# A change to a kernel

A Trainium2 kernel in raw Bass. Each change is traced through the code before it is run; then its result is given, and at the end why.

## The inputs

From the reference program:

~~~python
D_MODEL = 1024
BATCH = 1
SEQ = 512
DEPTH = 2
CHUNK = 64
Q_BLOCK = 128
MEM_LEN = 256
MLA_HEADS = 8
QK_NOPE_DIM = 64
QK_ROPE_DIM = 32
V_HEAD_DIM = 64
Q_LORA_RANK = 256
KV_LORA_RANK = 256
MLA_WIDTH = MLA_HEADS * V_HEAD_DIM
CONV_WIDTH = D_MODEL - MLA_WIDTH
CONV_TAPS = 31
IN_COLS = Q_LORA_RANK + KV_LORA_RANK + QK_ROPE_DIM + 2 * CONV_WIDTH
XA_HEADS = 4
XA_HEAD_DIM = D_MODEL // XA_HEADS
FFN_HIDDEN = ((8 * D_MODEL + 3 * 256 - 1) // (3 * 256)) * 256
ALPHA = (2.0 * DEPTH) ** 0.25
BETA = (8.0 * DEPTH) ** -0.25
ROPE_BASE = 10000.0
LN_EPS = 1e-5
RMS_EPS = 1e-6
DEPTH_2 = 1
HEAD_DIM = 64
ATTN_PAIRS = ((128, 1), (512, 4), (2048, 16))
ATTN_GROUPS = 3
ATTN_HEADS_PER_GROUP = 8
ATTN_BLOCK = 64
ROPE_THETA = 10000.0
RET_HEADS = 8
RET_QK_DIM = 64
RET_V_DIM = 128
RET_CHUNK = 128
MOE_GROUPS = 8
MOE_EXPERTS_PER_GROUP = 8
MOE_N_EXPERTS = MOE_GROUPS * MOE_EXPERTS_PER_GROUP
MOE_TOP_K = 2
MOE_HIDDEN = 512
MOE_BLOCK = 128
NORM_EPS = 1e-6
def setup_inputs(seed=0):
    out = dict(first_inputs(seed))
    for name, value in second_inputs(seed + 1).items():
        if name != "x":
            out[name + "_2"] = value
    return out
def setup_inputs(seed=0):
    import zlib
    import numpy as np
    out = dict(_drawn_inputs(seed))
    spreads = {}
    factors = {'mix_b_in': 4.368,
     'mla_q_norm': 8.0,
     'mla_kv_norm': 8.0,
     'conv_dw_b': 3.391,
     'conv_norm_g': 4.239,
     'conv_norm_b': 5.552,
     'norm_mix_w_2': 2.918,
     'b_branch_gate_2': 8.0,
     'ret_gn_w_2': 5.31,
     'norm_moe_w_2': 2.952,
     'moe_b_group_2': 6.906,
     'moe_b_expert_2': 7.187,
     'norm_final_w_2': 2.786}
    for name, (base, spread) in spreads.items():
        noise = np.random.default_rng([zlib.crc32(name.encode()), seed]).standard_normal(out[name].shape)
        drawn = base * np.exp(spread * noise) if base else spread * noise
        out[name] = jnp.asarray(drawn.astype(out[name].dtype))
    for name, factor in factors.items():
        out[name] = (out[name] * factor).astype(out[name].dtype)
    return out
~~~

## The kernel

This version passes the check below. Parts that the changes do not touch are left out, as marked.

~~~python
from contextlib import ExitStack, nullcontext
import numpy as np
import concourse.bass as bass
from concourse import mybir
F32 = mybir.dt.float32
F32R = mybir.dt.float32r
I32 = mybir.dt.int32
BF16 = mybir.dt.bfloat16
F16 = mybir.dt.float16
ALU = mybir.AluOpType
ACT = mybir.ActivationFunctionType
AX = mybir.AxisListType
P = 128
S = 512
NT = S // P
D = 1024
KD = D // P
DEPTH = 2
BANK = 512
MEM = 256
MT = MEM // P
HEADS, NOPE, ROPE, VDIM = 8, 64, 32, 64
# ... lines 23 to 29 left out
XHD = D // XH
# ... lines 31 to 36 left out
AH, AHD, NG = 8, 64, 3
# ... lines 38 to 40 left out
GROUPS, PER_GROUP = 8, 8
EXPERTS = GROUPS * PER_GROUP
EH = 512
CAP = 64
MORE = (2 * S - CAP) // CAP
BLOCKS = EXPERTS + MORE
NEG = -1.0e30
FAR = 1024.0
VCOLS = NG * P
PC_LAYER = 1 + 2 * CT + 4 + CT * TAPS + 3 * CT
PC_KR, PC_UA, PC_UG, PC_QN, PC_W = 0, 1, 1 + CT, 1 + 2 * CT, 5 + 2 * CT
# ... lines 52 to 58 stand in the diff
STAGES = ("setup", "mixer0", "cross0", "ffn0", "mixer1", "cross1", "ffn1", "attention", "retention", "merge",
          "router", "experts", "more", "combine")
LANES = ("tensor", "scalar", "vector", "gpsimd")
class Nothing:
    def then_inc(self, semaphore, by):
        return self
class Lane:
    def __init__(self, net, name, engine):
        self.net, self.name, self.engine = net, name, engine
        self.seen, self.count, self.stage, self.latest, self.cursor = {}, 0, None, (None, 0), 0
    def begin(self, stage):
        self.stage, self.count = stage, 0
    def wait_ge(self, semaphore, value):
        if value and self.seen.get(semaphore, 0) < value:
            self.seen[semaphore] = value
            if self.engine is not None:
                self.engine.wait_ge(self.net.handles[semaphore], value)
    def tick(self, *mark):
        semaphore = f"{self.stage}_{self.name}_done"
        self.count += 1
        self.latest = (semaphore, self.count)
        self.net.note(mark, self.latest)
        return self.net.handles.get(semaphore), 1
# ... lines 82 to 87 left out
    def own(self):
        return self.latest
    def matmul(self, *a, **k):
        return self.engine.matmul(*a, **k) if self.engine is not None else Nothing()
# ... lines 92 to 99 left out
    def tensor_tensor(self, *a, **k):
        return self.engine.tensor_tensor(*a, **k) if self.engine is not None else Nothing()
    def scalar_tensor_tensor(self, *a, **k):
        return self.engine.scalar_tensor_tensor(*a, **k) if self.engine is not None else Nothing()
# ... lines 104 to 128 left out
    def take(self, e, *product):
        n, mark = self.free.pop(0)
        if mark is not None:
            e.wait_ge(*self.net.at(*mark))
        self.net.bank_of[product] = n
        return self.net.psum[n]
    def give(self, product, *mark):
        self.free.append((self.net.bank_of[product], mark))
class Net:
# ... lines 138 to 150 left out
    def at(self, *mark):
        return self.marks.get(mark, (None, 0)) if self.counting else self.marks[mark]
    def bank(self, *product):
        return self.psum[self.bank_of[product]] if product in self.bank_of or not self.counting else self.psum[0]
# ... lines 155 to 166 left out
        at = (self.nc.sbuf_base + 31) // 32 * 32
# ... lines 168 to 171 left out
    def rounded(self, x):
        return bass.AP(self.twins[x.tensor.name], x.offset, x.ap)
# ... lines 174 to 178 left out
        at = self.work_at + 4 * self.taken
# ... lines 180 to 192 left out
    def memory(self):
# ... lines 194 to 196 left out
        self.x_tok = self.sb("x_tok", [P, NT, D])
# ... lines 198 to 202 left out
        self.cols = self.sb("cols", [P, PC_ALL])
        self.gain, self.shift = self.norm_room[:, 0:D], self.norm_room[:, D:2 * D]
        self.stat = self.sb("stat", [P, NT, 2, 6])
        self.mean_var = self.sb("mean_var", [P, NT, 2])
        self.root = self.sb("root", [P, NT, 8])
# ... lines 208 to 215 left out
        self.xT = self.sb_twin("xT", [P, KD, S])
# ... lines 217 to 337 left out
        W = GROUPS + EXPERTS
        carve_from(ret_at)
        self.hn_low, self.hn_high = carve("hn_low", NT, D, twin=True), carve("hn_high", NT, D, twin=True)
# ... lines 341 to 343 left out
        self.tri, self.ones = carve("tri", P), carve("ones", P)
        self.router_w = carve("router_w", KD, W)
        self.router_b = carve("router_b", W)
        self.down8, self.iota64 = carve("down8", 8), carve("iota64", EXPERTS)
        self.logits = carve("logits", NT, W)
# ... lines 349 to 352 left out
        self.both, self.rank, self.wide = (carve(n, NT, EXPERTS) for n in ("both", "rank", "wide"))
        self.local, self.from_far = carve("local", NT, EXPERTS), carve("from_far", EXPERTS)
# ... lines 355 to 361 left out
        self.chosen = [carve(f"chosen{j}", NT, 2, CAP, twin=True) for j in range(2)]
# ... lines 363 to 457 left out
    def add_slot(self, name, slot, *marks):
        self.slots.append((name, slot, marks))
# ... lines 460 to 472 left out
    def split_high(self, e, n):
        before = self.split_rank[n] - 3
# ... lines 475 to 477 left out
        e.activation(self.rounded(self.piece_high(n)), self.piece_flat(n), ACT.Copy).then_inc(*e.tick("high", n))
    def split_low(self, e, n):
# ... lines 480 to 482 left out
        e.tensor_tensor(self.rounded(flat), flat, self.rounded(self.piece_high(n)).bitcast(F32),
                        ALU.subtract).then_inc(*e.tick("split", n))
# ... lines 485 to 516 left out
    def product(self, e, out, lhs, rhs, kt, first=True, last=True):
        for k in range(kt):
# ... lines 519 to 524 left out
            for n, (x, y) in enumerate(terms):
                ins = e.matmul(out, x, y, start=(first and k == 0 and n == 0),
                               stop=(last and k == kt - 1 and n == len(terms) - 1))
        return ins
    def transposes(self, e, bank, blocks, width=P, lo=0):
        for j, block in enumerate(blocks):
            ins = e.transpose(bank[:, j * width:(j + 1) * width], block, self.ident[lo:lo + width, lo:lo + width])
        return ins
# ... lines 533 to 535 left out
        at = slice(half * S // 2, (half + 1) * S // 2)
        return lambda k: (self.xT[:, k, at], self.xT_low[:, k, at])
    def two_by_halves_pe(self, e, n, banks, key, marks):
        for half in range(2):
            for c in range(2):
# ... lines 541 to 544 left out
                ins = self.product(e, banks[c][:, half * S // 2:(half + 1) * S // 2], self.piece_cols(n, c * P, P),
                                   self.x_half(half), KD)
                ins.then_inc(*(e.tick(*marks[c]) if half else e.tick()))
# ... lines 548 to 575 left out
    def load_norm(self, e, key, g, b, *before):
        if before:
            e.wait_ge(*self.at(*before))
        gain, shift = self.norm_params(key)
        e.dma_start(gain[:, :], g.partition_broadcast(P)).then_inc(*e.lands("norm_param_loads", key, "gain"))
        if b is not None:
            e.dma_start(shift[:, :], b.partition_broadcast(P)).then_inc(*e.lands("norm_param_loads", key, "shift"))
    def root_dve(self, e, i, n, var, scale, eps, *mark):
        e.tensor_scalar(self.root[:, i, 0:n], var, scale, eps, ALU.mult, ALU.add).then_inc(*e.tick("arg", *mark))
    def root_pool(self, e, i, n, *mark):
# ... lines 586 to 588 left out
        e.tensor_tensor(r, r, self.power[:, 0:n], ALU.pow).then_inc(*e.tick("root", *mark))
    def out_tile_pe(self, e, key, kt, lhs, lhs_ready, half, k0, n, i):
        rows = self.piece_rows(n)
        last = k0 + rows == kt
        bank = self.psum[self.bank_of[key, half, i]] if k0 else self.banks.take(e, key, half, i)
# ... lines 594 to 596 left out
        self.product(e, bank[:, :], lambda k: lhs(k0 + k, i), self.piece_cols(n, 0, BANK), rows,
                     first=(k0 == 0), last=last).then_inc(*e.tick(key, "sum", half, i, k0))
# ... lines 599 to 634 left out
    def project_out_dve(self, e, key, label, kt, scale, normed, x_from, after=None, begun=0, late=0):
        pieces = 2 * len(range(0, kt, SLOT // BANK))
        first = max(pieces // 2, 3 if normed else 0)
# ... lines 638 to 649 left out
    def norm_dve(self, e, key, i):
        x = self.x_tok[:, i, :]
        gain, shift = self.norm_params(key)
# ... lines 653 to 740 left out
        bank = self.banks.take(e, "q_turn", layer, g)
# ... lines 742 to 749 left out
        bank = self.banks.take(e, "q_swap", layer, g)
# ... lines 751 to 754 left out
    def pair_pe(self, e, layer, h):
        bank = self.banks.take(e, "q", layer, h // 2)
        cols = slice(h * NOPE, (h + 2) * NOPE)
        self.product(e, bank[:, :], lambda k: self.up_q[:, k, cols], lambda k: self.cT[:, k, :], 2).then_inc(
            *e.tick("pe", "q", layer, h // 2))
        bank = self.banks.take(e, "k", layer, h // 2)
# ... lines 761 to 803 left out
    def mixer_pe(self, e, layer):
        e.begin(f"mixer{layer}")
        l, banks, at = layer, self.banks, self.at
# ... lines 807 to 844 left out
        bank = banks.take(e, "kr_swap", l)
# ... lines 846 to 864 left out
        for i in range(NT):
# ... lines 866 to 869 left out
            for k in range(2):
                ins = e.matmul(bank[:, :], self.cT[:, 2 + k, i * P:(i + 1) * P], self.up_kv[:, k, HEADS * NOPE:], start=(k == 0), stop=(k == 1))
# ... lines 872 to 874 left out
        for n in range(len(steps) + 3):
# ... lines 876 to 912 left out
            if 3 <= n:
# ... lines 914 to 917 left out
                bank, row = self.bank("y", l, h // 2), (h % 2) * VDIM
                e.wait_ge(*at("pT", l, n - 3))
                e.wait_ge(*at("v_tok", l, NT - 1))
                for j in range(i + 1):
                    ins = e.matmul(bank[row:row + VDIM, i * P:(i + 1) * P],
# ... lines 923 to 927 left out
        bank = self.banks.take(e, "zT", layer, i)
# ... lines 929 to 933 left out
    def half_keys_pe(self, e, layer, u):
# ... lines 935 to 943 left out
        cols = self.piece_cols(n, c % 2 * P, P)
# ... lines 945 to 950 left out
    def half_values_pe(self, e, layer, u):
# ... lines 952 to 960 left out
        cols = self.piece_cols(n, 0, 2 * P)
        self.product(e, self.bank("mem_v", layer, q, m)[:, 0:2 * P],
                     lambda k: self.memT[:, k0 + k, m * P:(m + 1) * P], lambda k: cols(k0 + k), KD // 2,
                     first=(k0 == 0), last=(k0 > 0)).then_inc(*e.tick("pe", "mem_v", layer, q, m, k0))
# ... lines 965 to 990 left out
        l, at = layer, self.at
# ... lines 992 to 1077 left out
        l, at = layer, self.at
# ... lines 1079 to 1158 left out
        bank = self.bank("zT", layer, i)
# ... lines 1160 to 1197 left out
    def cross_pe(self, e, layer):
        e.begin(f"cross{layer}")
        l, banks, at = layer, self.banks, self.at
# ... lines 1201 to 1212 left out
        for j in range(KD // 2):
            n = self.pe_piece(e, "cross query")
            both = (2 * j, 2 * j + 1)
# ... lines 1216 to 1233 left out
        for n in range(len(steps) + 3):
            if n < len(steps):
# ... lines 1236 to 1241 left out
                for k in range(2):
                    ins = e.matmul(bank[:, 0:MEM], self.qT[:, 2 * h + k, i * P:(i + 1) * P], self.mem_kT[:, 2 * h + k, :],
# ... lines 1244 to 1254 left out
            if 3 <= n and (n - 3) % NT == NT - 1:
                h = (n - 3) // NT
                for v in range(2):
# ... lines 1258 to 1260 left out
                    for m in range(MT):
                        ins = e.matmul(bank[:, :], self.mem_v[:, m, h * XHD + v * P:h * XHD + (v + 1) * P],
# ... lines 1263 to 1275 left out
        l, at, a = layer, self.at, self.a
# ... lines 1277 to 1322 left out
        l, at = layer, self.at
# ... lines 1324 to 1382 left out
    def ffn_pe(self, e, layer):
        e.begin(f"ffn{layer}")
        l, banks = layer, self.banks
        for part, f0, f1 in (("a", 0, FH), ("b", FH, FT)):
            for f in range(f0, f1, 2):
                both = range(f, min(f + 2, f1))
# ... lines 1389 to 1416 left out
        banks = [self.banks.take(e, "a_qk", 0, n) for n in range(2)]
# ... lines 1418 to 1456 left out
    def ffn_act(self, e, layer):
        e.begin(f"ffn{layer}")
        l, at, a = layer, self.at, self.a
        for part, f0, f1 in (("a", 0, FH), ("b", FH, FT)):
            for f in range(f0, f1, 2):
                both = range(f, min(f + 2, f1))
# ... lines 1463 to 1487 left out
    def ffn_dve(self, e, layer):
        e.begin(f"ffn{layer}")
        l, at = layer, self.at
        for part, f0, f1 in (("a", 0, FH), ("b", FH, FT)):
            for f in range(f0, f1, 2):
                both = range(f, min(f + 2, f1))
# ... lines 1494 to 1533 left out
    def square_act(self, e, i, out_row, key, *ready):
        for mark in ready:
            e.wait_ge(*self.at(*mark))
        e.activation(out_row, self.x_tok[:, i, :], ACT.Square, accum_out=self.small[:, 40 + i:41 + i]).then_inc(
            *e.tick(key, "squared", i))
    def rms_dve(self, e, i, out_row, gain, key, loaded, apart=1):
        self.rms_arg_dve(e, i, key)
        self.rms_row_dve(e, i, out_row, gain, key, loaded, apart)
    def rms_arg_dve(self, e, i, key):
        e.wait_ge(*self.at(key, "squared", i))
        self.root_dve(e, i, 1, self.small[:, 40 + i:41 + i], 1.0 / D, RMS_EPS, key, i)
    def rms_row_dve(self, e, i, out_row, gain, key, loaded, apart=1):
        e.wait_ge(*self.at("root", key, i))
        e.wait_ge(*self.at(*loaded))
        x = self.x_tok[:, i, :]
        if apart > 1:
            out_row = out_row.rearrange("p (t a) -> p t a", t=apart)
            x, gain = (v.rearrange("p (a t) -> p t a", t=apart) for v in (x, gain))
        e.scalar_tensor_tensor(out=out_row, in0=x, scalar=self.root[:, i, 0:1], in1=gain,
                               op0=ALU.mult, op1=ALU.mult).then_inc(*e.tick(key, "rms", i))
# ... lines 1554 to 1560 left out
        bank = self.bank("a_qk", pair, n)
# ... lines 1562 to 1577 left out
    def item_pe(self, e, pair, item):
# ... lines 1579 to 1594 left out
        bank, x = self.banks.take(e, "a_v", pair, n), self.x_tile(n)
        for part, piece in enumerate(self.held):
            rows = self.piece_rows(piece)
            e.wait_ge(*self.piece_ready(piece))
            ins = self.product(e, bank[:, 0:VCOLS], lambda k: x(part * rows + k), self.piece_cols(piece, 0, VCOLS), rows,
                               first=(part == 0), last=(part == 1))
            if part == 0 and n == NT - 1:
                ins.then_inc(*e.tick())
                self.release(e, piece)
        ins.then_inc(*e.tick("pe", "a_v", pair, n))
# ... lines 1605 to 1648 left out
    def attention_pe(self, e):
# ... lines 1650 to 1653 left out
        for n in range(len(steps) + 1):
            first, second, others = self.items_beside(n)
# ... lines 1656 to 1676 left out
    def scores_pe(self, e, n, pair, r):
# ... lines 1678 to 1684 left out
        for g in (1, 2):
            for hh, lo in enumerate(heads):
                ins = e.matmul(far[hh][:, (g - 1) * P:g * P], q[lo, g, mine], k_[lo, g, mine], start=True, stop=True)
        ins.then_inc(*e.tick("pe", "a_s", n))
# ... lines 1689 to 1698 left out
        bank = self.banks.take(e, "apT", n, 2)
# ... lines 1700 to 1702 left out
    def results_pe(self, e, n, pair, r):
        v = self.vs[pair % 2]
        bank = self.banks.take(e, "ay", pair) if r == 0 else self.bank("ay", pair)
# ... lines 1706 to 1709 left out
        for j, (g, tile) in enumerate(tiles):
            for hh in range(2):
                lo = hh * AHD
                ins = e.matmul(bank[lo:lo + AHD, r * P:(r + 1) * P], v[:, tile, g * P + lo:g * P + lo + AHD],
                               self.aprobsT[hh][:, j, :], start=(j == 0), stop=(j == 5))
        ins.then_inc(*e.tick("pe", "ay", n))
# ... lines 1716 to 1719 left out
    def attention_act(self, e):
        e.begin("attention")
        a, at = self.a, self.at
# ... lines 1723 to 1729 left out
        for n in range(len(steps) + 1):
            first, second, others = self.items_beside(n)
# ... lines 1732 to 1758 left out
        at = 4 * ((2 * n + hh) % 4)
# ... lines 1760 to 1772 left out
    def attention_dve(self, e):
# ... lines 1774 to 1777 left out
        for n in range(len(steps)):
            first, second, others = self.items_beside(n)
# ... lines 1780 to 1818 left out
    def tokens_by_pe(self, e, label, done):
        for half in range(2):
            for i in range(NT):
                self.banks.take(e, label, half, i)
            for k0 in (0, KD // 2):
                n = self.pe_piece(e, label)
                for i in range(NT):
                    e.wait_ge(*self.piece_ready(n))
                    self.product(e, self.bank(label, half, i)[:, :], lambda k: self.x_tile(i)(k0 + k),
                                 self.piece_cols(n, 0, BANK), KD // 2, first=(k0 == 0), last=(k0 > 0)).then_inc(
# ... lines 1829 to 1834 left out
        bank = self.banks.take(e, "rs", h, j)
# ... lines 1836 to 1841 left out
    def retention_pe(self, e):
        e.begin("retention")
        banks, at = self.banks, self.at
# ... lines 1845 to 1859 left out
        for h in range(RH):
# ... lines 1861 to 1866 left out
            for i in range(NT):
# ... lines 1868 to 1871 left out
                for j in range(NT):
                    ins = e.matmul(bank[:, i * P:(i + 1) * P], self.weigh[(4 * h + j) % 7][:, i * P:(i + 1) * P],
                                   self.v_r[h // 4][:, j, h % 4 * RV:(h % 4 + 1) * RV], start=(j == 0), stop=(j == NT - 1))
                ins.then_inc(*e.tick("pe", "ro", h, i))
# ... lines 1876 to 1880 left out
    def retention_act(self, e):
        e.begin("retention")
        a, at = self.a, self.at
# ... lines 1884 to 1924 left out
        for h in range(RH):
            for i in self.first_turns(h):
                self.rows_to_T_act(e, "y_retT", i, self.y_retT, parts=(0,))
            e.wait_ge(*at("root", "r", h))
            for i in range(NT):
                dst = self.y_ret[:, i, h * RV:(h + 1) * RV]
                e.wait_ge(*at("r_centered", h, i))
                e.activation(dst, dst, ACT.Copy, scale=self.root[:, h % 4, i:i + 1]).then_inc(*e.tick("r_out", h, i))
# ... lines 1933 to 1947 left out
        own = self.table(h)[:, (NT - 1) * P:NT * P]
# ... lines 1949 to 1951 left out
        at = (NT - 1 - j) * P
# ... lines 1953 to 1958 left out
    def retention_dve(self, e):
        e.begin("retention")
        at = self.at
# ... lines 1962 to 1968 left out
        e.tensor_scalar(e_, u_, 1.0, None, ALU.is_equal).then_inc(*e.tick())
# ... lines 1970 to 1981 left out
        e.scalar_tensor_tensor(out=self.lg, in0=d_, scalar=0.0, in1=l_, op0=ALU.min, op1=ALU.subtract).then_inc(
            *e.tick("lg"))
        for half in range(2):
            self.dve_piece(e, "retention gate")
            self.dve_piece(e, "retention gate")
            for i in range(NT):
                dst = self.y_ret[:, i, half * BANK:(half + 1) * BANK]
                e.wait_ge(*at("r_gate", half, i))
                e.wait_ge(*at("ret_norm", "gain"))
                e.tensor_tensor(dst, dst, self.gain[:, half * BANK:(half + 1) * BANK], ALU.mult).then_inc(
# ... lines 1992 to 2023 left out
        for h in range(RH):
# ... lines 2025 to 2037 left out
            rt = self.root[:, h % 4, 0:NT]
# ... lines 2039 to 2042 left out
            for i in range(NT):
                dst = self.y_ret[:, i, h * RV:(h + 1) * RV]
                e.scalar_tensor_tensor(out=dst, in0=bank[:, i * P:(i + 1) * P], scalar=self.mean_var[:, i, 0:1], in1=dst,
                                       op0=ALU.subtract, op1=ALU.mult).then_inc(*e.tick("r_centered", h, i))
# ... lines 2047 to 2050 left out
    def retention_pool(self, e):
        e.begin("retention")
        parts = MORE * CAP // 8
# ... lines 2054 to 2057 left out
        e.dma_start(self.y_slots[EXPERTS * CAP:, :].rearrange("(p r) d -> p r d", r=8),
                    self.shift[0:parts, :].unsqueeze(1).broadcast_to([parts, 8, D])).then_inc(
# ... lines 2060 to 2067 left out
        for h in range(RH):
            rt = self.root[:, h % 4, 0:NT]
            e.wait_ge(*self.at("arg", "r", h))
            e.wait_ge(*e.own())
            e.tensor_tensor(rt, rt, self.power[:, 0:NT], ALU.pow).then_inc(*e.tick("root", "r", h))
# ... lines 2073 to 2076 left out
    def merge_pe(self, e):
        e.begin("merge")
        banks, at = self.banks, self.at
        y_of = {"attention": (lambda k: (self.y_attT[:, k, :], self.y_attT_low[k]), NT, [("ay_split", pair) for pair in range(4)]),
                "retention": (lambda k: (self.y_retT[:, k, :], self.y_retT_low[:, k, :]), KD, self.x_marks("y_retT"))}
        for c0, branch in self.merge_groups():
# ... lines 2083 to 2095 left out
            for c in (c0, c0 + 1):
                bank = banks.take(e, "m_branch", branch, c)
                e.wait_ge(*self.piece_ready(n))
                for mark in ready:
                    e.wait_ge(*at(*mark))
                self.product(e, bank[:, :], self.piece_cols(n, (c - c0) * P, P), y_, kt).then_inc(
                    *e.tick("pe", "m_branch", branch, c))
# ... lines 2103 to 2112 stand in the diff
    def merge_act(self, e):
        e.begin("merge")
        at = self.at
        for c0, branch in self.merge_groups():
            self.act_piece(e, f"{branch}'s gate")
            for c in (c0, c0 + 1):
                at_ = PC_GATE + (KD if branch == "retention" else 0) + c
# ... lines 2120 to 2123 left out
                e.activation(self.merge_gate(c, branch), self.bank("m_gate", branch, c)[:, :], ACT.Sigmoid,
                             bias=self.cols[:, at_:at_ + 1]).then_inc(*e.tick("m_gate", branch, c))
# ... lines 2126 to 2133 left out
        self.load_norm(e, "moe_norm", self.a["norm_moe_w_2"][0], None, "r_gained", 1, NT - 1)
        self.project_out_act(e, "mixer out", KD)
    def merge_dve(self, e):
        e.begin("merge")
        at = self.at
        for c0, branch in self.merge_groups():
# ... lines 2140 to 2150 left out
            if branch == "retention":
                for c in (c0, c0 + 1):
                    low = self.mT_low[:, c, :]
                    b0, b1 = (self.merge_gate(c, b).rearrange("p (r a) -> p r a", r=DIL) for b in ("attention", "retention"))
                    e.wait_ge(*e.own())
                    e.tensor_tensor(low.rearrange("p (a r) -> p r a", r=DIL), b0, b1, ALU.add).then_inc(
                        *e.tick("m_sum", c))
# ... lines 2158 to 2186 stand in the diff
            ins = e.matmul(bank[:, n * EXPERTS:NT * EXPERTS], self.ones, both[:, 0:(NT - n) * EXPERTS], start=False,
# ... lines 2188 to 2204 stand in the diff
        e.begin("router")
# ... lines 2206 to 2227 stand in the diff
        for b in (0, 4):
            e.wait_ge(*self.at("pe", "hnT", i, b))
            e.activation(self.xT[:, b:b + 4, i * P:(i + 1) * P],
                         self.bank("hnT", i, b)[:, :].rearrange("p (j c) -> p j c", j=4), ACT.Copy).then_inc(
                *e.tick("hnT", i, b))
    def router_pool(self, e):
        e.begin("router")
        e.wait_ge(*self.at("m_sum", KD - 1))
        e.wait_ge(*e.own())
        e.memset(self.ones, 1.0).then_inc(*e.tick("ones"))
        for i in range(NT):
            self.root_pool(e, i, 1, "moe_norm", i)
    def first_best(self, e, out, scores, best):
        down = self.down8.unsqueeze(1).broadcast_to([P, NT, 8])
# ... lines 2242 to 2245 left out
        e.tensor_tensor(self.t8, scores, best.unsqueeze(2).broadcast_to([P, NT, 8]), ALU.is_equal).then_inc(*e.tick())
# ... lines 2247 to 2251 left out
        e.tensor_tensor(out, down, top.unsqueeze(2).broadcast_to([P, NT, 8]), ALU.is_equal).then_inc(*e.tick())
    def row(self, x, n):
        return x.unsqueeze(1).broadcast_to([P, NT, n])
    def router_dve(self, e):
        e.begin("router")
        at = self.at
        W = GROUPS + EXPERTS
        logits, oh_g, ohs, wide = self.logits, self.oh_g, self.ohs, self.wide
# ... lines 2260 to 2270 stand in the diff
                        logits[:, :, GROUPS:].rearrange("p i (g e) -> p i e g", g=GROUPS),
                        oh_g.unsqueeze(2).broadcast_to([P, NT, PER_GROUP, GROUPS]), ALU.mult).then_inc(*e.tick())
        s8 = self.s8
        e.wait_ge(*e.own())
        e.tensor_reduce(s8.rearrange("p i e -> p (i e)"), wide.rearrange("p i (e g) -> p (i e) g", e=PER_GROUP), AX.X,
# ... lines 2276 to 2279 left out
        self.first_best(e, ohs[1], s8, m2)
        e.wait_ge(*e.own())
        e.tensor_tensor(self.t8, ohs[0], ohs[1], ALU.add).then_inc(*e.tick())
        e.wait_ge(*e.own())
# ... lines 2284 to 2293 stand in the diff
        gmax, m1, m2, d_ = self.v4[0], self.v4[3], self.v4[4], self.v4[5]
        e.tensor_tensor(self.g8, self.logits[:, :, 0:GROUPS], gmax.unsqueeze(2).broadcast_to([P, NT, 8]),
                        ALU.subtract).then_inc(*e.tick("g8"))
        e.tensor_tensor(d_, m2, m1, ALU.subtract).then_inc(*e.tick("apart"))
        e.tensor_copy(rank.rearrange("p i e -> p (i e)"), self.bank("rank")[:, 0:NT * EXPERTS]).then_inc(
            *e.tick("rank_copied"))
        count = self.bank("count")[:, 0:EXPERTS]
        e.wait_ge(*at("pe", "count"))
        e.tensor_scalar(extra, count, float(CAP), None, ALU.is_gt).then_inc(*e.tick())
        for m in range(2, S // CAP):
            e.wait_ge(*e.own())
            e.scalar_tensor_tensor(out=extra, in0=count, scalar=float(m * CAP), in1=extra, op0=ALU.is_gt,
                                   op1=ALU.add).then_inc(*(e.tick("counted") if m == S // CAP - 1 else e.tick()))
        e.wait_ge(*e.own())
        e.wait_ge(*at("ones"))
        e.tensor_tensor_scan(ends, self.ones[:, 0:EXPERTS], extra, 0.0, ALU.mult, ALU.add).then_inc(*e.tick())
        e.wait_ge(*e.own())
        e.tensor_tensor(self.begins, ends, extra, ALU.subtract).then_inc(*e.tick())
        e.wait_ge(*e.own())
        e.tensor_tensor(self.e15, ends.unsqueeze(1).broadcast_to([P, MORE, EXPERTS]),
                        self.iota64[:, 0:MORE].unsqueeze(2).broadcast_to([P, MORE, EXPERTS]), ALU.is_le).then_inc(*e.tick())
# ... lines 2315 to 2323 left out
        at = self.at
# ... lines 2325 to 2337 left out
    def slots_dve(self, e, n):
# ... lines 2339 to 2341 left out
        e.tensor_tensor(pick.rearrange("p i (g e) -> p i g e", g=GROUPS),
                        self.oh_g.unsqueeze(3).broadcast_to([P, NT, GROUPS, PER_GROUP]),
                        self.ohs[n].unsqueeze(2).broadcast_to([P, NT, GROUPS, PER_GROUP]), ALU.mult).then_inc(*e.tick())
        for out, by in ((rk, self.rank), (ex, self.row(self.iota64, EXPERTS)), (bg, self.row(self.begins, EXPERTS))):
# ... lines 2346 to 2350 left out
        e.tensor_scalar(fl, rk, float(CAP), None, ALU.is_ge).then_inc(*e.tick())
        e.wait_ge(*e.own())
        e.scalar_tensor_tensor(out=bg, in0=bg, scalar=float(EXPERTS - 1), in1=ex, op0=ALU.add,
                               op1=ALU.subtract).then_inc(*e.tick())
# ... lines 2355 to 2359 left out
        e.scalar_tensor_tensor(out=self.slot_f[n], in0=bg, scalar=float(CAP), in1=rk, op0=ALU.mult,
# ... lines 2361 to 2363 left out
    def gather_pe(self, e, q):
        ch = self.chosen[q % 2]
        for half in range(2):
            bank = self.banks.take(e, "rows", q, half)
# ... lines 2368 to 2374 stand in the diff
                                   start=(i == 0 and part == 0), stop=(i == NT - 1 and part == 1))
            ins.then_inc(*e.tick("pe", "rows", q, half))
            self.banks.give(("rows", q, half), "rows", q, half)
    def rows_T_pe(self, e, q):
# ... lines 2379 to 2384 left out
    def hidden_pe(self, e, n, wg, wu):
        bank, x = self.banks.take(e, "hidden", n), self.xeT[n // 2 % 2]
        for half in range(2):
            e.wait_ge(*self.at("xeT", n // 2, half))
        for k in range(KD):
            for part, w in ((0, wg), (1, wu)):
                ins = e.matmul(bank[part * CAP:(part + 1) * CAP, :], x[:, k, n % 2, :], w(k),
                               start=(k == 0), stop=(k == KD - 1))
        ins.then_inc(*e.tick("pe", "hidden", n))
        self.banks.give(("hidden", n), "hidden", n)
    def hidden_T_pe(self, e, n):
        bank = self.banks.take(e, "ehidT", n)
        e.wait_ge(*self.at("hidden", n))
        self.transposes(e, bank, [self.hids[n % 2][:, j * P:(j + 1) * P] for j in range(EH // P)], CAP, CAP).then_inc(
            *e.tick("pe", "ehidT", n))
        self.banks.give(("ehidT", n), "ehidT", n)
    def out_pe(self, e, n, wd):
        bank, hT = self.banks.take(e, "out", n), self.ehidT[n % 2]
        e.wait_ge(*self.at("ehidT", n))
        for k in range(EH // P):
            for half in range(2):
                ins = e.matmul(bank[half * CAP:(half + 1) * CAP, :], hT[:, k, :],
                               wd[:, k, half * BANK:(half + 1) * BANK], start=(k == 0), stop=(k == EH // P - 1))
        ins.then_inc(*e.tick("pe", "out", n))
# ... lines 2409 to 2415 left out
    def experts_pe(self, e):
# ... lines 2417 to 2420 left out
        p01, p2h0, h12, memory = self.pair_slots
        self.add_slot("att", self.att_single, ("pe", "m_branch", "retention", KD - 1))
        self.add_slot("outs", self.outs_single, ("pe", "m_branch", "retention", KD - 1))
        self.add_slot("mT", self.mT_pair, ("merge_out", "summed", 1, NT - 1))
# ... lines 2425 to 2435 stand in the diff
        self.lower_pe(e, 0)
        self.gather_pe(e, 1)
        self.rows_T_pe(e, 1)
        self.hidden_T_pe(e, 1)
# ... lines 2440 to 2466 left out
    def silu_act(self, e, n):
# ... lines 2468 to 2470 left out
        e.activation(self.silus[n % 2], self.bank("hidden", n)[0:CAP, :], ACT.Silu).then_inc(*e.tick("e_silu", n))
    def hidden_T_act(self, e, n):
        e.wait_ge(*self.at("pe", "ehidT", n))
        e.activation(self.ehidT[n % 2].rearrange("p a b -> p (a b)"), self.bank("ehidT", n)[:, 0:4 * CAP],
                     ACT.Copy).then_inc(*e.tick("ehidT", n))
    def out_act(self, e, n, semaphore):
# ... lines 2477 to 2483 left out
        for half in range(2):
            e.dma_start(self.y_slots[n * CAP:(n + 1) * CAP, half * BANK:(half + 1) * BANK],
                        o[half * CAP:(half + 1) * CAP, :]).then_inc(*e.lands(f"{semaphore}{n % 3}", "stored", n, half))
# ... lines 2487 to 2516 left out
    def hidden_dve(self, e, n):
# ... lines 2518 to 2521 left out
        silu, up = (v.rearrange("p (a t) -> p t a", t=EH // P)
                    for v in (self.silus[n % 2], self.bank("hidden", n)[CAP:2 * CAP, :]))
        e.tensor_tensor(out, silu, up, ALU.mult).then_inc(
            *e.tick("hidden", n))
# ... lines 2526 to 2540 stand in the diff
                self.rows_T_dve(e, n // 2)
            if n == 0:
                self.counts_dve(e)
            if n in (3, 4):
# ... lines 2545 to 2576 left out
    def more_chosen_dve(self, e, first):
        q = first // 2
        e.wait_ge(*self.at("pe", "rows", q - 2, 1))
        for n in (first, first + 1):
            base = float(n * CAP)
            for i in range(NT):
                ch, tmp = self.chosen[q % 2][:, i, n - first, :], self.wide[:, i, 0:CAP]
                e.wait_ge(*e.own())
                e.tensor_scalar(self.rounded(ch), self.iota64, base, self.slot_f[0][:, i:i + 1], ALU.add,
                                ALU.is_equal).then_inc(*e.tick())
                e.wait_ge(*e.own())
                e.tensor_scalar(tmp, self.iota64, base, self.slot_f[1][:, i:i + 1], ALU.add, ALU.is_equal).then_inc(*e.tick())
                e.wait_ge(*e.own())
                e.tensor_tensor(self.rounded(ch), self.rounded(ch).bitcast(F32), tmp, ALU.add).then_inc(
                    *(e.tick("chosen", q) if (n, i) == (first + 1, NT - 1) else e.tick()))
# ... lines 2592 to 2608 left out
        before, latest = dict(e.seen), e.latest
# ... lines 2610 to 2618 left out
    def combine_act(self, e):
        e.begin("combine")
        e.wait_ge(*self.at("pe", "rows", EXPERTS // 2 - 1, 1))
        e.dma_start(self.last_gain, self.a["norm_final_w_2"].partition_broadcast(P)).then_inc(
            *e.lands("last_norm_load", "last_norm", "gain"))
# ... lines 2624 to 2653 left out
        self.banks = Banks(self)
# ... lines 2655 to 2705 left out
    def sync(self, e):
        last_up = max(n for n, (label, _, _) in enumerate(self.plan) if label == "ffn up")
        for i, n in ((0, 0), (1, None), (2, 1), (3, None)):
            e.dma_start(self.x_tok[:, i, :], self.a["x"][0, i * P:(i + 1) * P, :]).then_inc(
# ... lines 2710 to 2720 left out
        for i in range(NT):
            e.wait_ge(*self.at("last_norm", "rms", i))
            e.dma_start(self.result[0, i * P:(i + 1) * P, :], self.results[i]).then_inc(*e.lands("stores", "written", i))
    def count(self):
# ... lines 2725 to 2731 left out
def both_blocks(nc, a, result):
    with ExitStack() as ctx:
        net = Net(nc, ctx, a, result)
        net.count()
# ... lines 2736 to 2792 left out
def columns(inputs):
    out = np.zeros((P, PC_ALL), np.float32)
    tile = lambda v: np.asarray(v).reshape(-1, P).T
    for l in range(DEPTH):
        o = l * PC_LAYER
        b = np.asarray(inputs["mix_b_in"])[l]
# ... lines 2799 to 2802 left out
        out[:, o + PC_QN:o + PC_QN + 2] = tile(np.asarray(inputs["mla_q_norm"])[l])
        out[:, o + PC_QN + 2:o + PC_QN + 4] = tile(np.asarray(inputs["mla_kv_norm"])[l])
        w = np.asarray(inputs["conv_dw_w"])[l].reshape(TAPS, CT, P)
        out[:, o + PC_W:o + PC_W + CT * TAPS] = w.transpose(2, 1, 0).reshape(P, CT * TAPS)
        out[:, o + PC_DWB:o + PC_DWB + CT] = tile(np.asarray(inputs["conv_dw_b"])[l])
# ... lines 2808 to 2813 stand in the diff
           "ln3_g", "ln3_b", "norm_mix_w_2", "w_in_2", "ret_gn_w_2", "w_attn_branch_2", "w_ret_branch_2",
           "w_out_2", "norm_moe_w_2", "moe_w1_2", "moe_w3_2", "moe_w2_2", "norm_final_w_2"]
def arranged(inputs):
    arrays = {n: np.ascontiguousarray(inputs[n]) for n in _DIRECT}
    arrays["cols"] = columns(inputs)
    w = np.asarray(inputs["w_in_2"])[0][:, :3 * NG * AH * AHD].reshape(D, 3, NG, AH // 2, P)
# ... lines 2820 to 2824 left out
    arrays["decays"] = np.concatenate([inputs["ret_decay_fwd_2"], inputs["ret_decay_bwd_2"]])
    arrays["router_w"] = np.concatenate([inputs["moe_w_group_2"][0], inputs["moe_w_expert_2"][0]], axis=1)
    arrays["router_b"] = np.concatenate([inputs["moe_b_group_2"][0], inputs["moe_b_expert_2"][0]])
    arrays.update(constants())
    return arrays
def kernel(**inputs):
# ... lines 2831 to 2833 left out
    arrays = {f"in_{n}": v for n, v in arranged(inputs).items()}
# ... lines 2835 to 2840 left out
~~~

## The check

Each version is built for the chip and then run in the instruction-level simulator with its race detector on. The run must end, and the outputs must be finite and agree with the reference within bounds. A version can fail by a data race, a semaphore race, a deadlock, NaN or inf, wrong values, a read of memory that it has not written, or a refusal by the build. The simulator fills memory that was never written with NaN and refuses most reads of bytes that still belong to an earlier tile.

## Change 1, to the kernel above

~~~diff
--- before.py
+++ after.py
@@ -52,7 +52,8 @@
 PC_DWB = PC_W + CT * TAPS
 PC_CNG, PC_CNB = PC_DWB + CT, PC_DWB + 2 * CT
 PC_GATE = DEPTH * PC_LAYER
-PC_ALL = PC_GATE + 2 * KD
+PC_NORM = PC_GATE + 2 * KD
+PC_ALL = PC_NORM + KD
 SLOT = KD * BANK // 2
 WORK = 107 * 256
 XT_LOW_AT = 84 * 256
@@ -2103,10 +2104,14 @@
                 banks.give(("m_branch", branch, c), "m_half", branch, c)
             self.release(e, n)
         def turned(i):
-            if i:
+            if i == 0:
+                for j in (0, 1):
+                    self.rows_to_T_pe_f32(e, j)
                 return
+            self.banks.take(e, "router", 0)
             for j in (0, 1):
-                self.rows_to_T_pe_f32(e, j)
+                self.logits_pe(e, j)
+            self.rows_to_T_pe_f32(e, 2)
         self.project_out_pe(e, "merge_out", "mixer out", KD,
                             lambda k, i: (self.mT[:, k, i * P:(i + 1) * P], self.mT_low[:, k, i * P:(i + 1) * P]),
                             lambda k: ("m_split", k), turned)
@@ -2158,29 +2163,34 @@
                     e.wait_ge(*at("m_high", c))
                     self.low_of(e, low, low, self.mT[:, c, :]).then_inc(*e.tick("m_split", c))
         def normed(i):
-            self.rms_dve(e, i, self.hn_low[:, i, :], self.gain[:, :], "moe_norm", ("moe_norm", "gain"), KD)
+            if i == 0:
+                e.wait_ge(*at("router_tables", "iota"))
+                e.tensor_tensor(self.router_w, self.router_w,
+                                self.cols[:, PC_NORM:PC_NORM + KD].unsqueeze(2).broadcast_to([P, KD, GROUPS + EXPERTS]),
+                                ALU.mult).then_inc(*e.tick("router_w"))
+            if i < NT - 1:
+                self.rms_dve(e, i, self.hn_low[:, i, :], self.gain[:, :], "moe_norm", ("moe_norm", "gain"), KD)
             if i == 2:
                 self.hn_split_dve(e, 0)
         self.project_out_dve(e, "merge_out", "mixer out", KD, 1.0, False, lambda i: ("ffn1b", "normed", i), normed)
     def router_pe(self, e):
         e.begin("router")
         banks, at = self.banks, self.at
-        W = GROUPS + EXPERTS
-        bank = banks.take(e, "router")
-        e.wait_ge(*at("router_tables", "iota"))
-        for i in range(NT):
-            if i % 2 == 0:
-                self.rows_to_T_pe_f32(e, 2 + i // 2)
-            for b in (0, 4):
-                e.wait_ge(*at("hnT", i, b))
-            for k in range(KD):
-                ins = e.matmul(bank[:, i * W:(i + 1) * W], self.xT[:, k, i * P:(i + 1) * P], self.router_w[:, k, :],
-                               start=(k == 0), stop=(k == KD - 1))
-            ins.then_inc(*(e.tick("pe", "router") if i == NT - 1 else e.tick()))
-        banks.give(("router",), "logits")
-        bank = banks.take(e, "rank")
+        self.rows_to_T_pe_f32(e, NT - 1)
+        self.logits_pe(e, 2)
+        banks.give(("router", 0), "logits", 2)
+        banks.take(e, "router", 1)
+        self.logits_pe(e, NT - 1)
+        banks.give(("router", 1), "logits", NT - 1)
+        bank = banks.take(e, "first_rank")
         e.wait_ge(*at("both"))
         e.wait_ge(*at("ones"))
+        e.matmul(bank[:, 0:2 * NT], self.tri, self.both[:, :, 0:2], start=True, stop=False).then_inc(*e.tick())
+        for n in range(1, NT):
+            ins = e.matmul(bank[:, 2 * n:2 * NT], self.ones, self.both[:, 0:NT - n, 0:2], start=False, stop=(n == NT - 1))
+        ins.then_inc(*e.tick("pe", "first_rank"))
+        banks.give(("first_rank",), "first_local")
+        bank = banks.take(e, "rank")
         both = self.both.rearrange("p i e -> p (i e)")
         e.matmul(bank[:, 0:NT * EXPERTS], self.tri, both, start=True, stop=False).then_inc(*e.tick())
         for n in range(1, NT):
@@ -2188,17 +2198,28 @@
                            stop=(n == NT - 1))
         ins.then_inc(*e.tick("pe", "rank"))
         banks.give(("rank",), "rank_copied")
-        bank = banks.take(e, "count")
+    def count_pe(self, e):
+        bank = self.banks.take(e, "count")
         for j in range(NT):
             ins = e.matmul(bank[:, 0:EXPERTS], self.ones, self.both[:, j, :], start=(j == 0),
                            stop=(j == NT - 1))
         ins.then_inc(*e.tick("pe", "count"))
-        banks.give(("count",), "counted")
+        self.banks.give(("count",), "counted")
+    def logits_pe(self, e, i):
+        W = GROUPS + EXPERTS
+        bank = self.bank("router", i // 3)
+        e.wait_ge(*self.at("router_w"))
+        for b in (0, 4):
+            e.wait_ge(*self.at("hnT", i, b))
+        for k in range(KD):
+            ins = e.matmul(bank[:, i * W:(i + 1) * W], self.xT[:, k, i * P:(i + 1) * P], self.router_w[:, k, :],
+                           start=(k == 0), stop=(k == KD - 1))
+        ins.then_inc(*e.tick("pe", "router", i))
     def rows_to_T_pe_f32(self, e, i):
         for b in (0, 4):
             bank = self.banks.take(e, "hnT", i, b)
-            e.wait_ge(*self.at("moe_norm", "rms", i))
-            self.transposes(e, bank, [self.hn_low[:, i, (b + j) * P:(b + j + 1) * P] for j in range(4)]).then_inc(
+            e.wait_ge(*self.at("merge_out", "added", 1, i))
+            self.transposes(e, bank, [self.x_tok[:, i, (b + j) * P:(b + j + 1) * P] for j in range(4)]).then_inc(
                 *e.tick("pe", "hnT", i, b))
             self.banks.give(("hnT", i, b), "hnT", i, b)
     def router_act(self, e):
@@ -2206,22 +2227,28 @@
         a, at = self.a, self.at
         e.wait_ge(*at("m_sum", KD - 1))
         for name, dst, src in (("tri", self.tri, a["c_tri"]),
-                               ("w", self.router_w, a["router_w"].rearrange("(p t) n -> p t n", p=P)),
+                               ("w", self.router_w, a["router_w"].rearrange("(t p) n -> p t n", p=P)),
                                ("b", self.router_b, a["router_b"].partition_broadcast(P)),
                                ("down", self.down8, a["c_down8"].partition_broadcast(P)),
                                ("iota", self.iota64, a["c_iota64"].partition_broadcast(P))):
             e.dma_start(dst, src).then_inc(*e.lands("side_loads", "router_tables", name))
-        for i in range(NT):
-            self.square_act(e, i, self.hn_high[:, i, :], "moe_norm", ("merge_out", "added", 1, i))
-            if i:
-                self.hn_turned_act(e, i - 1)
-                self.hn_high_act(e, i - 1)
+        square = lambda i: self.square_act(e, i, self.hn_high[:, i, :], "moe_norm", ("merge_out", "added", 1, i))
+        square(0)
+        square(1)
+        self.hn_high_act(e, 0)
+        square(2)
+        self.hn_turned_act(e, 0)
+        self.hn_turned_act(e, 1)
+        self.hn_high_act(e, 1)
+        self.hn_turned_act(e, 2)
+        self.hn_high_act(e, 2)
         self.hn_turned_act(e, NT - 1)
+        square(NT - 1)
         self.hn_high_act(e, NT - 1)
     def hn_high_act(self, e, i):
+        e.wait_ge(*self.at("moe_norm", "rms", i))
         self.high_of(e, self.hn_high[:, i, :], self.hn_low[:, i, :]).then_inc(*e.tick("hn_high", i))
     def hn_split_dve(self, e, i):
-        e.wait_ge(*self.at("pe", "hnT", i, 4))
         e.wait_ge(*self.at("hn_high", i))
         self.low_of(e, self.hn_low[:, i, :], self.hn_low[:, i, :], self.hn_high[:, i, :]).then_inc(*e.tick("hn_split", i))
     def hn_turned_act(self, e, i):
@@ -2260,11 +2287,16 @@
         gmax, m1, m2 = self.v4[0], self.v4[3], self.v4[4]
         e.wait_ge(*at("router_tables", "iota"))
         e.tensor_scalar(self.from_far, self.iota64, -1.0, FAR, ALU.mult, ALU.add).then_inc(*e.tick())
-        for i in range(1, NT):
+        for i in range(1, NT - 1):
             self.hn_split_dve(e, i)
-        e.wait_ge(*at("pe", "router"))
-        e.tensor_tensor(logits, self.bank("router")[:, 0:NT * W].rearrange("p (i w) -> p i w", i=NT),
-                        self.row(self.router_b, W), ALU.add).then_inc(*e.tick("logits"))
+        for i in range(NT):
+            if i == NT - 1:
+                self.rms_arg_dve(e, i, "moe_norm")
+            e.wait_ge(*at("pe", "router", max(i, 2)))
+            e.wait_ge(*at("root", "moe_norm", i))
+            e.scalar_tensor_tensor(out=logits[:, i, :], in0=self.bank("router", i // 3)[:, i * W:(i + 1) * W],
+                                   scalar=self.root[:, i, 0:1], in1=self.router_b, op0=ALU.mult,
+                                   op1=ALU.add).then_inc(*e.tick("logits", i))
         self.first_best(e, oh_g, logits[:, :, 0:GROUPS], gmax)
         e.wait_ge(*e.own())
         e.tensor_tensor(wide.rearrange("p i (e g) -> p i e g", e=PER_GROUP),
@@ -2284,10 +2316,26 @@
         e.tensor_tensor(self.both.rearrange("p i (g e) -> p i g e", g=GROUPS),
                         oh_g.unsqueeze(3).broadcast_to([P, NT, GROUPS, PER_GROUP]),
                         self.t8.unsqueeze(2).broadcast_to([P, NT, GROUPS, PER_GROUP]), ALU.mult).then_inc(*e.tick("both"))
+        self.rms_row_dve(e, NT - 1, self.hn_low[:, NT - 1, :], self.gain[:, :], "moe_norm", ("moe_norm", "gain"), KD)
+        first = self.local[:, :, 0:2]
+        e.wait_ge(*at("pe", "first_rank"))
+        e.scalar_tensor_tensor(out=first, in0=self.both[:, :, 0:2], scalar=FAR,
+                               in1=self.bank("first_rank")[:, 0:2 * NT].rearrange("p (i e) -> p i e", i=NT),
+                               op0=ALU.mult, op1=ALU.subtract).then_inc(*e.tick("first_local"))
+        e.wait_ge(*e.own())
+        self.chosen_dve(e, 0)
+        self.hn_split_dve(e, NT - 1)
         e.wait_ge(*at("pe", "rank"))
+        e.wait_ge(*at("chosen", 0))
         e.scalar_tensor_tensor(out=self.local.rearrange("p i e -> p (i e)"), in0=self.both.rearrange("p i e -> p (i e)"),
                                scalar=FAR, in1=self.bank("rank")[:, 0:NT * EXPERTS], op0=ALU.mult,
                                op1=ALU.subtract).then_inc(*e.tick("local"))
+    def chosen_dve(self, e, n):
+        for i in range(NT):
+            e.tensor_tensor(self.rounded(self.chosen[n // 2 % 2][:, i, :, :]),
+                            self.from_far.unsqueeze(1).broadcast_to([P, 2, CAP]),
+                            self.local[:, i, n:n + 2].unsqueeze(2).broadcast_to([P, 2, CAP]),
+                            ALU.is_equal).then_inc(*(e.tick("chosen", n // 2) if i == NT - 1 else e.tick()))
     def counts_dve(self, e):
         at = self.at
         rank, ends, extra = self.rank, self.ends, self.extra
@@ -2368,7 +2416,6 @@
             e.wait_ge(*self.at("chosen", q))
             for i in range(NT):
                 e.wait_ge(*self.at("hn_split", i))
-            for i in range(NT):
                 for part, hn in enumerate((self.hn_high, self.hn_low)):
                     ins = e.matmul(bank[:, :], self.rounded(ch[:, i, :, :].rearrange("p a c -> p (a c)")),
                                    self.rounded(hn[:, i, half * BANK:(half + 1) * BANK]),
@@ -2425,11 +2472,12 @@
         self.add_slot("01", p01, piece[0], piece[1])
         self.add_slot("20", p2h0, piece[2], high[0])
         self.add_slot("12", h12, high[1], high[2])
+        self.add_slot("xT", self.xT[:, :, :].rearrange("p k s -> p (k s)"), ("pe", "router", NT - 1))
         self.add_slot("norms", memory, ("moe_norm", "rms", NT - 1), ("pe", "m_branch", "retention", KD - 1))
-        self.add_slot("xT", self.xT[:, :, :].rearrange("p k s -> p (k s)"), ("pe", "router"))
         assert len(self.slots) == self.dense + 8
         self.gather_pe(e, 0)
         self.rows_T_pe(e, 0)
+        self.count_pe(e)
         self.upper_pe(e, 0)
         self.upper_pe(e, 1)
         self.hidden_T_pe(e, 0)
@@ -2526,15 +2574,11 @@
     def experts_dve(self, e):
         e.begin("experts")
         for n in range(EXPERTS + 1):
-            if n < EXPERTS and n % 2 == 0:
+            if 0 < n < EXPERTS and n % 2 == 0:
                 e.wait_ge(*self.at("local"))
                 if n >= 4:
                     e.wait_ge(*self.at("pe", "rows", n // 2 - 2, 1))
-                for i in range(NT):
-                    e.tensor_tensor(self.rounded(self.chosen[n // 2 % 2][:, i, :, :]),
-                                    self.from_far.unsqueeze(1).broadcast_to([P, 2, CAP]),
-                                    self.local[:, i, n:n + 2].unsqueeze(2).broadcast_to([P, 2, CAP]),
-                                    ALU.is_equal).then_inc(*(e.tick("chosen", n // 2) if i == NT - 1 else e.tick()))
+                self.chosen_dve(e, n)
             if n >= 1:
                 self.hidden_dve(e, n - 1)
             if n < EXPERTS and n % 2 == 0:
@@ -2808,6 +2852,7 @@
         out[:, o + PC_CNG:o + PC_CNG + CT] = tile(np.asarray(inputs["conv_norm_g"])[l])
         out[:, o + PC_CNB:o + PC_CNB + CT] = tile(np.asarray(inputs["conv_norm_b"])[l])
     out[:, PC_GATE:PC_GATE + 2 * KD] = tile(np.asarray(inputs["b_branch_gate_2"])[0])
+    out[:, PC_NORM:PC_NORM + KD] = tile(np.asarray(inputs["norm_moe_w_2"])[0])
     return out
 _DIRECT = ["x", "mem", "positions", "mix_w_in", "mix_b_in", "mla_w_uq", "mla_w_ukv", "mix_w_o",
            "ln1_g", "ln1_b", "xa_w_q", "xa_w_kv", "xa_w_o", "ln2_g", "ln2_b", "ffn_w_in", "ffn_w_down",
~~~

### Trace

1. The hunks in order.
   - `PC_NORM` adds KD = 8 columns to `cols` (32 bytes per partition).
   - `turned` now issues logits for tiles 0 and 1 and the transposes of tile 2.
   - `normed` scales `router_w` in place and leaves out row 3.
   - `router_pe` uses two logits banks and adds a `first_rank` bank of 8 columns.
   - `count_pe` moves into experts; `logits_pe` is new; transposes read `x_tok` in place of `hn_low`.
   - `router_act` loads `router_w` as `(t p)` and reorders squares, copies and high parts.
   - `router_dve` applies root and bias per tile, and does row 3, `chosen` 0 and split 3 itself.
   - `gather_pe` merges its loops; slots "xT" and "norms" swap; `experts_dve` skips n = 0; the host fills `PC_NORM`.

2. Algebra and layout. Formerly `hn_low` was stored with `apart` = KD, so block t, partition a held feature 8a+t, matching `(p t)`. Block k of plain `x_tok` holds feature 128k+p, matching `(t p)`. `tile(v)` puts v[128t+p] at [p, t], which is the gain for the same element. The logits become root · (x·(gW)) + b, with `op0=ALU.mult, op1=ALU.add`. This equals the old value up to rounding.

3. `router_w`: who writes before whom? The DMA lands, DVE waits `at("router_tables", "iota")`, multiplies and ticks "router_w"; PE waits `self.at("router_w")`. The loads come from `router_act`, after `merge_act`. Could that wait stall DVE in `normed(0)`? The old `normed(0)` already needed `squared` 0, which ACT issues after the same five loads. No new cycle. `cols` is read by ACT as the gate bias, and DVE consumes those gates in `m_sum`, so its load is already behind DVE.

4. Removed waits. `router_pe` lost its wait on the tables, yet it still reads `tri`. It waits `at("both")`, and DVE waited iota before computing `both`, so `tri` is ordered. `hn_split_dve` lost its wait on PE; PE's old reader of `hn_low` is gone, since `rows_to_T_pe_f32` reads `x_tok`. The remaining reader before the split is ACT's high copy, covered by `at("hn_high", i)`. The transposes wait `("merge_out", "added", 1, i)`, the second half's add, which follows the first half's add on DVE.

5. ACT order by hand: square 0, square 1, high 0 (waits rms 0), square 2, turned 0, turned 1, high 1, turned 2, high 2, turned 3, square 3, high 3. Can `normed(2)` wait on something behind it? It needs squared 2, which needs high 0 and so rms 0, done in `normed(0)`. Its split 0 needs high 0. Both lie earlier. PE's logits 0 need turned 0, behind square 2, which needs added(1, 2). For that, tile (1, 2) must be issued on PE before the second `turned`. The body of `project_out_pe` is left out, so the calls of `turned` are not visible. The old `turned(0)` already waited for rms 1, so calls trail the tiles; a call for each of i = 1, 2, 3 would take `("router", 0)` thrice, but no printed line shows such calls.

6. Tile 3. PE transposes row 3 after added(1, 3); ACT's turned 3 precedes square 3, so PE's logits 3 do not need square 3. DVE runs splits 1 and 2 (high 1 and high 2 precede turned 3), reads rows 0 to 2 after `("pe", "router", 2)`, then `rms_arg_dve` 3, waits logits 3 and root 3. Pool's `root_pool` 3 is last in its loop and needs only that arg. After `both`, `rms_row_dve` 3 writes `hn_low`; ACT's high 3 waits rms 3; DVE's split 3 waits high 3. The chain is acyclic.

7. PSUM. Bank router 0 holds columns 0 to 215 (W = 72), router 1 columns 216 to 287. Does DVE read a bank while PE writes it? `max(i, 2)` holds the first three reads until all three groups are in; PE then writes router 1, another bank. Each later `start=True` clears written-bits over the whole bank, but the Trainium skill's PSUM page says data stays, and earlier groups are complete.

8. Bank reuse. Router 0 is given with `"logits", 2` before router 1 is taken. DVE reaches logits 2 without needing router 1, so even that bank would not deadlock PE. `first_rank` is given with "first_local", whose DVE inputs are already issued on PE. The `rank` bank waits "rank_copied", in `counts_dve`; that needs `pe count`, now issued right after `rows_T_pe(0)` and before the hidden products. DVE calls `counts_dve` at n = 0 after `rows_T_dve(0)`. No loop.

9. `first_rank` values. tri × `both[:, :, 0:2]` fills 8 columns; n = 1, 2, 3 add ones × the earlier tiles into columns 2n to 7, all inside the first matmul's written columns. This is `rank` restricted to experts 0 and 1. The moving operand is [128, 4, 2] against an output of [128, 8]: 8 elements per partition on both sides, with a regular step. The Trainium skill does not forbid a stepped moving operand; a builder's shape comparison is not visible.

10. `local`. The slice is written, `e.wait_ge(*e.own())` orders `chosen` 0, and the full write waits `at("chosen", 0)`, closing the write-after-read. The scalar form has one PSUM input, `in1`, which VectorE permits. At n = 2 `experts_dve` waits "local". `chosen[0]` is first written after DVE waited on PE past all of merge, so older users of that area on PE are done.

11. `gather_pe` waits split i just before row i; split i implies high i. The xT slot waits logits 3, the last reader of `xT`. The norms slot waits rms 3, still the last printed reader of `gain`; placing it after xT matches that later time. `xT` is written by ACT after `pe hnT`, which follows merge's PE reads.

12. Names. `W` is gone from `router_pe` and no printed line there uses it. `("pe", "router")` and `("logits",)` without an index have no printed reader left. `PC_ALL` grows by 32 bytes.

13. Weighing. No printed line yields a fault. The riskiest new accesses are `logits_pe` inside `turned`, closed by its waits on "router_w" and "hnT", and the early `chosen` 0, closed by the own wait and `at("chosen", 0)`. The unseen call sites of `turned` and the three-dimensional moving operand remain residual risks. The forecast is a pass.

Verdict before the run: it passes the check (chance of passing: 80 in 100).

### Result

The version passed the check. It also gave the right result on a Trainium2 chip.

## Why change 1 passed

A near version failed with a data race:

~~~text
PsumBankConflict: PSUM bank conflict (core 0): PE WRITE(bank6) and the earlier DVE READ(bank6) both use PSUM bank 6, partitions 0-31, and nothing orders them: the earlier instruction is DVE instruction #1948 and engine PE is only synchronized with DVE instructions through #1943.
[cut]
~~~

From that version to this one:

~~~diff
--- before.py
+++ after.py
@@ -2109,5 +2109,5 @@
                     self.rows_to_T_pe_f32(e, j)
                 return
-            self.banks.take(e, "router")
+            self.banks.take(e, "router", 0)
             for j in (0, 1):
                 self.logits_pe(e, j)
@@ -2179,6 +2179,8 @@
         self.rows_to_T_pe_f32(e, NT - 1)
         self.logits_pe(e, 2)
+        banks.give(("router", 0), "logits", 2)
+        banks.take(e, "router", 1)
         self.logits_pe(e, NT - 1)
-        banks.give(("router",), "logits", NT - 1)
+        banks.give(("router", 1), "logits", NT - 1)
         bank = banks.take(e, "first_rank")
         e.wait_ge(*at("both"))
@@ -2206,5 +2208,5 @@
     def logits_pe(self, e, i):
         W = GROUPS + EXPERTS
-        bank = self.bank("router")
+        bank = self.bank("router", i // 3)
         e.wait_ge(*self.at("router_w"))
         for b in (0, 4):
@@ -2291,7 +2293,7 @@
             if i == NT - 1:
                 self.rms_arg_dve(e, i, "moe_norm")
-            e.wait_ge(*at("pe", "router", i))
+            e.wait_ge(*at("pe", "router", max(i, 2)))
             e.wait_ge(*at("root", "moe_norm", i))
-            e.scalar_tensor_tensor(out=logits[:, i, :], in0=self.bank("router")[:, i * W:(i + 1) * W],
+            e.scalar_tensor_tensor(out=logits[:, i, :], in0=self.bank("router", i // 3)[:, i * W:(i + 1) * W],
                                    scalar=self.root[:, i, 0:1], in1=self.router_b, op0=ALU.mult,
                                    op1=ALU.add).then_inc(*e.tick("logits", i))
@@ -2325,4 +2327,5 @@
         self.hn_split_dve(e, NT - 1)
         e.wait_ge(*at("pe", "rank"))
+        e.wait_ge(*at("chosen", 0))
         e.scalar_tensor_tensor(out=self.local.rearrange("p i e -> p (i e)"), in0=self.both.rearrange("p i e -> p (i e)"),
                                scalar=FAR, in1=self.bank("rank")[:, 0:NT * EXPERTS], op0=ALU.mult,
~~~

The easiest place to break is the logits bank. DVE now reads each tile's logits on its own, while PE still has later tiles to write. With W = 72 all four tiles would fit one bank (288 columns), and PE's products for tile 3 wait only on "router_w" and ACT's "hnT".

The near version kept one bank and let DVE read tile i after `at("pe", "router", i)`. Nothing then held PE's later groups behind those reads. Its message reports a PE write and an earlier DVE read, both in bank 6, with PE synchronized with DVE only through #1943 and the read being #1948. It does not name the tiles; likely the read is of an early tile and the write is tile 2's products.

Two edits close this. `max(i, 2)` delays the reads of tiles 0, 1 and 2 until PE has finished all three groups. `self.bank("router", i // 3)` puts tile 3 in a separate bank, taken after `banks.give(("router", 0), "logits", 2)`, so even reuse of the same bank waits for those reads. Disjoint columns would not help: the Trainium skill's PSUM page says any two of the three PSUM engines on one bank and quadrant at once collide, and the message applies the same bank rule. No run of the near version on the chip is shown.

The trace in hindsight. The forecast was right. Step 7 decided it: it asked whether DVE reads a bank while PE writes it and closed that with `max(i, 2)` and the second bank. Step 8 covered reuse of the bank. Step 8 is loose: in `counts_dve` the copy that ticks "rank_copied" stands before the wait on `pe count`, so only the counting after it needs that mark.

Some steps rested on unseen lines. Step 4 lets the "iota" mark cover the load of `tri`, which depends on how the left-out `lands` counts "side_loads". Step 5 left open how often `turned` is called, and step 9 left open the builder's view of a [128, 4, 2] moving operand. The pass, together with the right result on the chip, shows that none of these broke the kernel.

To carry over. When a reader of a PSUM bank is split so that it starts before the bank's last matmul group, check that each later PE write to that bank waits for the reads or goes to another bank; separate columns in one bank and quadrant do not order the two engines.
